# A change to a kernel

A Trainium2 kernel in Tile. Each change is traced through the code before it is run; then its result is given, and at the end why.

## The inputs

From the reference program:

~~~python
D_MODEL = 2048
BATCH = 1
SEQ = 256
DEPTH = 1
EPS = 1e-6
ROPE_THETA = 10000.0
Q_BLOCK = 128
MLA_HEADS = 8
MLA_Q_RANK = 768
MLA_KV_RANK = 512
MLA_NOPE = 128
MLA_ROPE = 64
MLA_V = 128
MLA_QK = MLA_NOPE + MLA_ROPE
DIFF_HEADS = 8
DIFF_HD = 64
DIFF_VD = 2 * DIFF_HD
PEER_HEADS = 8
PEER_NKEYS = 128
PEER_EXPERTS = PEER_NKEYS * PEER_NKEYS
PEER_QDIM = 256
PEER_HALF = PEER_QDIM // 2
PEER_TOPK = 16
PEER_CHUNK = 128
OFF_CQ = 0
OFF_CKV = OFF_CQ + MLA_Q_RANK
OFF_KR = OFF_CKV + MLA_KV_RANK
OFF_DQ = OFF_KR + MLA_ROPE
OFF_DK = OFF_DQ + DIFF_HEADS * 2 * DIFF_HD
OFF_DV = OFF_DK + DIFF_HEADS * 2 * DIFF_HD
OFF_GATE = OFF_DV + DIFF_HEADS * DIFF_VD
IN_COLS = OFF_GATE + 2 * D_MODEL
DEPTH_2 = 2
RET_HEADS = 4
RET_HEAD_DIM = D_MODEL // 2 // RET_HEADS
RET_WIDTH = RET_HEADS * RET_HEAD_DIM
CONV_WIDTH = D_MODEL - RET_WIDTH
CONV_K = 3
RET_CHUNK = 128
EVEN_IN = 4 * RET_WIDTH + 4 * CONV_WIDTH
ATTN_HEAD_DIM = 64
ATTN_Q_HEADS = D_MODEL // ATTN_HEAD_DIM
WINDOW = 128
def setup_inputs(seed=0):
    out = dict(first_inputs(seed))
    for name, value in second_inputs(seed + 1).items():
        if name != "x":
            out[name + "_2"] = value
    return out
def setup_inputs(seed=0):
    import zlib
    import numpy as np
    out = dict(_drawn_inputs(seed))
    spreads = {}
    factors = {'b_gate': 4.206,
     'g_cq': 5.305,
     'g_ckv': 3.95,
     'od_norm_w_2': 8.0,
     'od_q_norm_w_2': 8.0,
     'od_k_norm_w_2': 8.0,
     'od_sinks_2': 56.242}
    for name, (base, spread) in spreads.items():
        noise = np.random.default_rng([zlib.crc32(name.encode()), seed]).standard_normal(out[name].shape)
        drawn = base * np.exp(spread * noise) if base else spread * noise
        out[name] = __import__('jax').numpy.asarray(drawn.astype(out[name].dtype))
    for name, factor in factors.items():
        out[name] = (out[name] * factor).astype(out[name].dtype)
    return out
~~~

## The kernel

This version passes the check below. Parts that the changes do not touch are left out, as marked.

~~~python
import math
from collections import deque
from contextlib import ExitStack
import numpy as np
import concourse.bacc as bacc
import concourse.bass as bass
import concourse.tile as tile
from concourse import mybir
from concourse.bass_utils import run_bass_kernel_spmd
from concourse.masks import make_identity
F32 = mybir.dt.float32
F32R = mybir.dt.float32r
F16 = mybir.dt.float16
U32 = mybir.dt.uint32
AF = mybir.ActivationFunctionType
ALU = mybir.AluOpType
AX = mybir.AxisListType
PSUM = bass.MemoryType.PSUM
P = 128
T = 256
D = 2048
EPS = 1e-6
NEG = -1e30
LAMBDA_INIT = 0.8 - 0.6 * math.exp(-0.3 * 0)
GAINS = [("g_norm1", 16), ("g_cq", 6), ("g_ckv", 4), ("g_norm2", 16), ("g_final", 16),
         ("ev_norm", 16), ("od_norm", 16), ("g_subln", 1)]
GOFF = {}
_o = 0
for _n, _k in GAINS:
    GOFF[_n] = _o
    _o += _k
NGAIN = _o
LOOK = 3
VPE = 1024
class Builder:
    def __init__(self, tc, d, ctx):
        self.tc, self.nc, self.d, self.ctx = tc, tc.nc, d, ctx
        pool = lambda name, bufs, **kw: ctx.enter_context(tc.tile_pool(name=name, bufs=bufs, **kw))
        self.cst = pool("cst", 1)
        self.sl = pool("sl", 1)
        self.rawp = pool("rawp", 4)
        self.hip = pool("hip", 4)
        self.lop = pool("lop", 4)
        self.evp = pool("evp", 6)
        self.smp = pool("smp", 4)
        self.accp = pool("accp", 4, space=PSUM)
        self.trp = pool("trp", 2, space=PSUM)
        self.sdp = pool("sdp", 2, space=PSUM)
        self.queue = deque()
        self.hook = None
        self.tasks = []
        self.credit = 0.0
        self.now = 0
        self.seq = 0
        self.plan = []
        self.ready = {}
        self.nprep = 0
        self.ncons = 0
    def slot(self, tag, shape, dt=F32, name=None):
        return self.sl.tile(shape, dt, tag=tag, name=name or tag)
    def pair(self, tag, dt, name):
        t = self.slot(tag, [P, 32, T], dt, name=name)
        return t[:, 0:16], t[:, 16:32]
    def ev(self, shape=(P, 512), dt=F32):
        return self.evp.tile(list(shape), dt, tag="ev", name="ev")
    def at(self, shape=(P, 512), dt=F32):
        return self.atp.tile(list(shape), dt, tag="at", name="at")
    def acc(self):
        return self.accp.tile([P, 512], F32, tag="acc", name="acc")
    def tr(self):
        return self.trp.tile([P, 512], F32, tag="tr", name="tr")
    def sd(self):
        return self.sdp.tile([P, 512], F32, tag="sd", name="sd")
    def small(self, n, tag, dt=F32, bufs=None):
        return self.smp.tile([P, n], dt, tag=tag, name=tag, **({"bufs": bufs} if bufs else {}))
    def add_plan(self, w):
        nb, kc, _, kk, n = w.shape
        step = 2 if n <= 512 else 1
        for b in range(nb):
            for c in range(kc):
                for k0 in range(0, kk, step):
                    self.plan.append((w[b, c][:, k0:min(kk, k0 + step)], min(step, kk - k0), n))
    def prep(self, upto):
        nc = self.nc
        while self.nprep < min(upto, len(self.plan)):
            src, ks, n = self.plan[self.nprep]
            raw = self.rawp.tile([P, ks, n], F32, tag="raw", name="raw")
            nc.sync.dma_start(raw, src)
            hi = self.hip.tile([P, ks, n], F32R, tag="hi", name="hi")
            lo = self.lop.tile([P, ks, n], F32R, tag="lo", name="lo")
            nc.scalar.activation(hi, raw, AF.Copy)
            nc.vector.tensor_tensor(lo, raw, hi.bitcast(F32), op=ALU.subtract)
            self.ready[self.nprep] = [(hi[:, k], lo[:, k]) for k in range(ks)]
            self.nprep += 1
    def next_part(self):
        self.prep(self.ncons + 1 + LOOK)
        parts = self.ready.pop(self.ncons)
        self.ncons += 1
        return parts
    def spawn(self, gen, label=""):
        if gen is None:
            return
        self.seq += 1
        self.advance([gen, 0, self.seq, label, True], new=True)
    def later(self, fn, label=""):
        self.seq += 1
        self.queue.append((fn, self.seq, label))
    def advance(self, task, new=False):
        try:
            wait = next(task[0])
            task[1] = self.now + (wait or 1)
            if new:
                self.tasks.append(task)
        except StopIteration:
            if not new:
                self.tasks.remove(task)
    def tick(self, rate=0.0):
        self.now += 1
        for task in list(self.tasks):
            if task[1] <= self.now:
                self.advance(task)
        self.credit = min(self.credit + rate, 2.0)
        while self.credit >= 1.0 and self.queue:
            fn, seq, label = self.queue[0]
            if any(t[2] < seq and t[4] for t in self.tasks):
                break
            self.credit -= 1.0
            self.queue.popleft()
            self.advance([fn(), 0, seq, label, False], new=True)
    def settle(self):
        while any(t[4] for t in self.tasks):
            self.tick()
    def flush(self, label=None):
        busy = lambda: (any(label is None or t[3] == label for t in self.tasks)
                        or any(label is None or l == label for _, _, l in self.queue))
        while busy():
            self.tick(1.0)
    def dense(self, w, lhs, evac, rate=0.5):
        nc = self.nc
        nb, kc, _, kk, n = w.shape
        for b in range(nb):
            accs = [self.acc() for _ in range(2)]
            k = 0
            while k < kc * kk:
                if b == 0 and k >= (kc - 1) * kk:
                    self.settle()
                for wh, wl in self.next_part():
                    for t in range(2):
                        xh, xl = lhs(k, t)
                        o = accs[t][:, :n]
                        nc.tensor.matmul(o, xh, wh, start=(k == 0), stop=False)
                        nc.tensor.matmul(o, xh, wl, start=False, stop=False)
                        nc.tensor.matmul(o, xl, wh, start=False, stop=(k == kc * kk - 1))
                    k += 1
                self.tick(rate)
                if self.hook:
                    self.hook()
            for t in range(2):
                self.spawn(evac(b, t, accs[t][:, :n]))
# ... lines 160 to 173 left out
    def transpose4(self, row, n=4):
        ps = self.tr()
        for j in range(n):
            self.nc.tensor.transpose(ps[:, j * P:(j + 1) * P], row[:, j * P:(j + 1) * P], self.ident)
        return ps.rearrange("p (k t) -> p k t", t=P)[:, :n]
    def split_evac(self, ps, hi, lo, gain=None, scale=1.0, row_gain=None):
        nc = self.nc
        n = ps.shape[1]
# ... lines 182 to 192 left out
    def row_to_lhs(self, row, HI, LO, kt, t, n=4, gain=None, scale=1.0):
        ps = self.transpose4(row, n)
        s = slice(t * P, (t + 1) * P)
        self.split_evac(ps, HI[:, kt:kt + n, s], LO[:, kt:kt + n, s],
                        None if gain is None else gain[:, kt:kt + n], scale)
    def rope(self, u, H, half, cos, sin, out):
        nc = self.nc
        w = H * 2 * half
        v = lambda a: a.rearrange("p (h s d) -> p h s d", s=2, d=half)
        m1, m2 = self.at([P, w]), self.at([P, w])
        cb = cos.unsqueeze(1).to_broadcast([P, 2 * H, half])
        sb = sin.unsqueeze(1).to_broadcast([P, 2 * H, half])
        f = lambda a: a.rearrange("p (h d) -> p h d", d=half)
        nc.vector.tensor_tensor(f(m1), f(u), cb, op=ALU.mult)
        nc.vector.tensor_tensor(f(m2), f(u), sb, op=ALU.mult)
        self.rope_combine(m1, m2, half, out)
    def rope_combine(self, m1, m2, half, out):
        nc = self.nc
        v = lambda a: a.rearrange("p (h s d) -> p h s d", s=2, d=half)
        a, b = v(m1), v(m2)
        nc.vector.tensor_tensor(out[:, :, 0], a[:, :, 0], b[:, :, 1], op=ALU.subtract)
        nc.vector.tensor_tensor(out[:, :, 1], a[:, :, 1], b[:, :, 0], op=ALU.add)
    def softmax_bank(self, ps, nh, W, mask, scale, sink=None):
# ... lines 216 to 235 left out
        if sink is not None:
            es = self.small(nh, "sm_es")
            nc.vector.tensor_tensor(es, sink, nm, op=ALU.add)
            nc.scalar.activation(es, es, AF.Exp)
            nc.vector.tensor_tensor(sm, sm, es, op=ALU.add)
        rr = self.small(nh, "sm_r")
        nc.vector.reciprocal(rr, sm)
        return s, rr
    def p_transposed(self, p, n=4):
        flat = p.rearrange("p h w -> p (h w)")
        ps = self.tr()
        for j in range(n):
            self.nc.tensor.transpose(ps[:, j * P:(j + 1) * P], flat[:, j * P:(j + 1) * P], self.ident)
        pT = self.at([P, n, P])
        self.nc.scalar.activation(pT, ps.rearrange("p (k t) -> p k t", t=P)[:, :n], AF.Copy)
        return pT
    def load(self, tile_, src):
        self.nc.gpsimd.dma_start(tile_, src)
    def cload(self, name, shape, dt=F32, pool=None):
        t = (pool or self.cst).tile(shape, dt, tag=name, name=name)
        self.load(t, self.d[name])
        return t
    def bload(self, name, n, pool=None):
        t = (pool or self.cst).tile([P, n], F32, tag=name, name=name)
        self.load(t, self.d[name].to_broadcast([P, n]))
        return t
    def build(self):
        nc, d = self.nc, self.d
        for w in ("w_ckvq", "w_kr", "w_ukv", "w_uq", "w_dqkv", "w_gate", "w_oa", "w_out1", "w_qp"):
            if w == "w_oa":
                wa, wb = d["w_oa"], d["w_ob"]
                for b in range(4):
                    for ww in (wa, wb):
                        self.add_plan(ww[b:b + 1])
            else:
                self.add_plan(d[w])
        for w in ("ev_in", "ev_out", "od_in", "od_out"):
            self.add_plan(d[w])
        cst = self.cst
        self.mhalf = cst.tile([P, 8], F32, tag="mhalf", name="mhalf")
        nc.gpsimd.memset(self.mhalf, -0.5)
        self.ident = cst.tile([P, P], F32, tag="ident", name="ident")
        make_identity(nc, self.ident)
        wz = cst.tile([P, 512], F16, tag="wz", name="wz")
        nc.vector.memset(wz, 0.0)
        wp = self.sd()
        for _ in range(14):
            nc.tensor.matmul(wp, wz[:, :P], wz, start=True, stop=True)
        self.block1()
        self.peer()
        self.even()
        self.odd()
    def stat_sum(self, ss4, tag):
        out = self.cst.tile([P, 2], F32, tag=tag + "_ss", name=tag + "_ss")
        self.nc.vector.tensor_reduce(out, ss4, axis=AX.X, op=ALU.add)
        return out
    def block1(self):
        nc, d, cst = self.nc, self.d, self.cst
        ph = ExitStack()
        ppool = ph.enter_context(self.tc.tile_pool(name="ph1", bufs=1))
        self.atp = ph.enter_context(self.tc.tile_pool(name="at1", bufs=8))
        gains = cst.tile([P, NGAIN], F32, tag="gains", name="gains")
        nc.sync.dma_start(gains, d["gains"])
        G = lambda n: gains[:, GOFF[n]:GOFF[n] + dict(GAINS)[n]]
        self.G = G
        h1 = self.pair("A", F32R, "h1")
        h1h, h1l = h1
        xt_all = self.slot("B", [P, 16, T], name="xt")
# ... lines 304 to 313 left out
        ss1 = cst.tile([P, 2], F32, tag="ss1", name="ss1")
        xr = self.slot("D", [P, 2, D])
        nc.sync.dma_start(xr, d["x"])
        junk = self.slot("G", [P, 2, D], name="junk")
        for t in range(2):
            nc.scalar.activation(junk[:, t], xr[:, t], AF.Square, accum_out=ss1[:, t:t + 1])
        r1 = cst.tile([P, 2], F32, tag="r1", name="r1")
# ... lines 321 to 327 left out
        lq = ppool.tile([P, 4, 64], F32, tag="lq", name="lq")
        self.load(lq.rearrange("p a b -> p (a b)"), d["lambda_qk"].to_broadcast([P, 256]))
        lp = ppool.tile([P, 2, 64], F32, tag="lp", name="lp")
        lqv = lq.rearrange("p (a b) c -> p a b c", b=2)
        nc.vector.tensor_tensor(lp, lqv[:, :, 0], lqv[:, :, 1], op=ALU.mult)
        ls = ppool.tile([P, 2], F32, tag="ls", name="ls")
        nc.vector.tensor_reduce(ls, lp, axis=AX.X, op=ALU.add)
        nc.scalar.activation(ls, ls, AF.Exp)
        nlam = ppool.tile([P, 1], F32, tag="nlam", name="nlam")
# ... lines 337 to 341 left out
        cgain = cst.tile([P, 10], F32, tag="cgain", name="cgain")
        nc.vector.tensor_copy(cgain[:, 0:4], G("g_ckv"))
        nc.vector.tensor_copy(cgain[:, 4:10], G("g_cq"))
        ssl = cst.tile([P, 2, 3], F32, tag="ssl", name="ssl")
        rkv = cst.tile([P, 2], F32, tag="rkv", name="rkv")
        rq = cst.tile([P, 2], F32, tag="rq", name="rq")
# ... lines 348 to 351 left out
        def ev_lat(b, t, ps):
            row = self.ev()
            nc.scalar.activation(row, ps, AF.Copy, scale=r1[:, t:t + 1])
            j = self.ev()
            nc.scalar.activation(j, row, AF.Square, accum_out=ssl[:, t, b:b + 1])
            yield 2
            self.row_to_lhs(row, clh, cll, 4 * b, t, 4, cgain)
# ... lines 359 to 375 left out
        sq = cst.tile([P, 2], F32, tag="sq", name="sq")
        nc.vector.tensor_tensor(sq, ssl[:, :, 1], ssl[:, :, 2], op=ALU.add)
        self.rsqrt(rq, sq, 2, 768)
        def to_T(row, dst, n, t):
            tp = self.transpose4(row, n)
            nc.vector.tensor_copy(dst[:, :, t * P:(t + 1) * P], tp)
        def ev_ukv(b, t, ps):
            if b < 2:
                row = self.ev()
                nc.scalar.activation(row, ps, AF.Copy, scale=rkv[:, t:t + 1])
                yield 2
                to_T(row, knT[:, 4 * b:4 * b + 4], 4, t)
            else:
                nc.scalar.activation(vM[:, t, (b - 2) * 512:(b - 1) * 512], ps, AF.Copy, scale=rkv[:, t:t + 1])
        def ev_uq(b, t, ps):
            row = self.ev()
            nc.scalar.activation(row, ps, AF.Copy, scale=rq[:, t:t + 1])
            if b < 2:
                yield 2
                to_T(row, qnT[:, 4 * b:4 * b + 4], 4, t)
            else:
                rr = self.ev()
                self.rope(row, 8, 32, cos64[:, t], sin64[:, t],
                          rr.rearrange("p (h s d) -> p h s d", h=8, s=2))
                yield 2
                to_T(rr, qrT, 4, t)
# ... lines 402 to 405 left out
        def mla_unit(t, h0, nh):
            W = P * (t + 1)
# ... lines 408 to 435 left out
        dv = ppool.tile([P, 2, 1024], F32, tag="dv", name="dv")
        def ev_dqkv(b, t, ps):
            if b < 4:
                row = self.ev()
                nc.scalar.activation(row, ps, AF.Copy, scale=r1[:, t:t + 1])
                rr = self.ev()
                self.rope(row, 8, 32, cos64[:, t], sin64[:, t],
                          rr.rearrange("p (h s d) -> p h s d", h=8, s=2))
                yield 2
                to_T(rr, dqk[:, 4 * b:4 * b + 4], 4, t)
            else:
                nc.scalar.activation(dv[:, t, (b - 4) * 512:(b - 3) * 512], ps, AF.Copy, scale=r1[:, t:t + 1])
# ... lines 448 to 452 left out
        def diff_unit(t, h0, nh, first, last):
            W = P * (t + 1)
# ... lines 455 to 503 left out
        def ev_gate(b, t, ps):
            if t == 0:
                bg = ppool.tile([P, 512], F32, tag="bg", name="bg")
                self.load(bg, d["b_gate"][:, b * 512:(b + 1) * 512].to_broadcast([P, 512]))
                bgs[0] = bg
            dst = (ga if b < 4 else gb)[:, t, (b % 4) * 512:(b % 4 + 1) * 512]
            nc.vector.scalar_tensor_tensor(dst, ps, r1[:, t:t + 1], bgs[0], op0=ALU.mult, op1=ALU.add)
            nc.scalar.activation(dst, dst, AF.Tanh, scale=0.5)
# ... lines 512 to 514 left out
        oT = lambda o: (lambda k, t: (oTh[:, o + k, t * P:(t + 1) * P], oTl[:, o + k, t * P:(t + 1) * P]))
        xres = self.slot("D", [P, 2, D], name="xres")
        self.xres = xres
        self.load(xres, d["x"])
        for b in range(4):
            sl = slice(b * 512, (b + 1) * 512)
            def ev_a(_, t, ps, sl=sl):
                nc.vector.scalar_tensor_tensor(ga[:, t, sl], ga[:, t, sl], 1.0, ps, op0=ALU.add, op1=ALU.mult)
            def ev_b(_, t, ps, sl=sl, b=b):
                nc.vector.scalar_tensor_tensor(gb[:, t, sl], gb[:, t, sl], 1.0, ps, op0=ALU.add, op1=ALU.mult)
                nc.vector.tensor_tensor(ga[:, t, sl], ga[:, t, sl], gb[:, t, sl], op=ALU.add)
                yield 2
                self.row_to_lhs(ga[:, t, sl], mTh, mTl, 4 * b, t, 4, scale=0.5)
            self.dense(d["w_oa"][b:b + 1], oT(0), ev_a)
            self.dense(d["w_ob"][b:b + 1], oT(8), ev_b)
        h2h, h2l = self.pair("B", F32R, "h2")
        ss2 = cst.tile([P, 2, 4], F32, tag="ss2", name="ss2")
        def ev_out(b, t, ps):
            sl = slice(b * 512, (b + 1) * 512)
            nc.vector.tensor_tensor(xres[:, t, sl], ps, xres[:, t, sl], op=ALU.add)
            j = self.ev()
            nc.scalar.activation(j, xres[:, t, sl], AF.Square, accum_out=ss2[:, t, b:b + 1])
            yield 2
            self.row_to_lhs(xres[:, t, sl], h2h, h2l, 4 * b, t, 4, G("g_norm2"))
        mT = lambda k, t: (mTh[:, k, t * P:(t + 1) * P], mTl[:, k, t * P:(t + 1) * P])
        self.dense(d["w_out1"], mT, ev_out)
        self.h2 = lambda k, t: (h2h[:, k, t * P:(t + 1) * P], h2l[:, k, t * P:(t + 1) * P])
        s2 = self.stat_sum(ss2, "r2")
        self.r2 = cst.tile([P, 2], F32, tag="r2", name="r2")
        self.rsqrt(self.r2, s2, 2, D)
        ph.close()
    def peer(self):
        nc, d, cst = self.nc, self.d, self.cst
        ph = ExitStack()
        pp = ph.enter_context(self.tc.tile_pool(name="ph2", bufs=1))
        self.atp = ph.enter_context(self.tc.tile_pool(name="at2", bufs=3))
        dgp = ph.enter_context(self.tc.tile_pool(name="dgp", bufs=4))
        r2, xres = self.r2, self.xres
        sk = self.cload("skT", [P, 2, P], pool=pp)
        io = pp.tile([P, 16], F32, tag="io", name="io")
        nc.gpsimd.iota(io, [[1, 16]], base=0, channel_multiplier=0, allow_small_or_imprecise_dtypes=True)
        eidx = pp.tile([P, 2, P], U32, tag="eidx", name="eidx")
        gate = pp.tile([P, 2, P], F32, tag="gate", name="gate")
        dots = pp.tile([P, 2, P], F32, tag="dots", name="dots")
        wsl = pp.tile([P, 2, P], F32, tag="wsl", name="wsl")
        sc1 = pp.tile([P, 4, 512], F32, tag="sc1", name="sc1")
        hj = self.slot("A", [P, 8, D // 2], name="hj")
        hrow = hj[:, 0:4].rearrange("p (t a) c -> p t (a c)", t=2)
        gbc = hj[:, 4:6].rearrange("p a c -> p (a c)")
        junk = hj[:, 6].bitcast(F16)
        eq = hj[:, 7]
        nc.sync.dma_start(gbc, d["g_norm2"].to_broadcast([P, D]))
        for t in range(2):
            nc.vector.scalar_tensor_tensor(hrow[:, t], xres[:, t], r2[:, t:t + 1], gbc, op0=ALU.mult, op1=ALU.mult)
        gslot = self.slot("G", [P, 4, D], name="gslot")
        base = [gslot[:, i] for i in range(4)] + [gbc]
        free = deque(base)
        ready = [[0, 0], [0, 0]]
        def top16(vals, v, ix, tmp):
            nc.vector.max(v[:, 0:8], vals)
            nc.vector.max_index(ix[:, 0:8], v[:, 0:8], vals)
            nc.vector.match_replace(tmp, v[:, 0:8], vals, -3.0e38)
            nc.vector.max(v[:, 8:16], tmp)
            nc.vector.max_index(ix[:, 8:16], v[:, 8:16], tmp)
        def rt(n, tag, dt=F32):
            return pp.tile([P, n], dt, tag=tag, name=tag, bufs=2)
        def route(b, t, sc):
            sl = slice(32 * b, 32 * b + 32)
            V = rt(64, "rt_v").rearrange("p (h w s) -> p h w s", h=2, w=2)
            I = rt(64, "rt_i", U32).rearrange("p (h w s) -> p h w s", h=2, w=2)
            for j in range(4):
                tmp = self.at([P, P])
                top16(sc[:, j * P:(j + 1) * P], V[:, j // 2, j % 2], I[:, j // 2, j % 2], tmp)
                yield 1
            tab = rt(64, "rt_tab").rearrange("p (h w s) -> p h w s", h=2, w=2)
            nc.vector.tensor_copy(tab, I)
            nc.vector.tensor_scalar(tab[:, :, 0], tab[:, :, 0], float(P), None, op0=ALU.mult)
            cand = self.at([P, 2, 16, 16])
            nc.vector.tensor_tensor(cand, V[:, :, 0].unsqueeze(3).to_broadcast([P, 2, 16, 16]),
                                    V[:, :, 1].unsqueeze(2).to_broadcast([P, 2, 16, 16]), op=ALU.add)
            cs = rt(32, "rt_cs")
            ci = rt(32, "rt_ci", U32)
            for i in range(2):
                tmp = self.at([P, 256])
                s = slice(i * 16, (i + 1) * 16)
                top16(cand[:, i].rearrange("p a b -> p (a b)"), cs[:, s], ci[:, s], tmp)
                yield 1
            ab = rt(64, "rt_ab", U32).rearrange("p (k w) -> p k w", w=2)
            nc.vector.tensor_single_scalar(ab[:, :, 0], ci, 4, op=ALU.logical_shift_right)
            nc.vector.tensor_single_scalar(ab[:, :, 1], ci, 15, op=ALU.bitwise_and)
            f = rt(64, "rt_f").rearrange("p (k w) -> p k w", w=2)
            nc.vector.tensor_copy(f, ab)
            q = eq.rearrange("p (k w a) -> p k w a", w=2, a=16)
            nc.vector.tensor_tensor(q.rearrange("p k w a -> p (k w) a"),
                                    f.rearrange("p k w -> p (k w)").unsqueeze(2).to_broadcast([P, 64, 16]),
                                    io.unsqueeze(1).to_broadcast([P, 64, 16]), op=ALU.is_equal)
            yield 1
            q4 = eq.rearrange("p (h s a) -> p h s a", h=2, s=16)
            nc.vector.tensor_tensor(q4, q4, tab.rearrange("p h w s -> p h (w s)").unsqueeze(2).to_broadcast([P, 2, 16, 32]),
                                    op=ALU.mult)
            e = rt(32, "rt_e")
            nc.vector.tensor_reduce(e, eq.rearrange("p (k a) -> p k a", a=32), axis=AX.X, op=ALU.add)
            nc.vector.tensor_copy(eidx[:, t, sl], e)
            ready[t][0] = 32 * b + 32
            yield 1
            gv = gate[:, t, sl].rearrange("p (h s) -> p h s", s=16)
            c = cs.rearrange("p (h s) -> p h s", s=16)
            nc.vector.tensor_tensor(gv, c, c[:, :, 0:1].to_broadcast([P, 2, 16]), op=ALU.subtract)
            nc.scalar.activation(gate[:, t, sl], gate[:, t, sl], AF.Exp)
            s2 = self.small(2, "s2")
            nc.vector.tensor_reduce(s2, gv, axis=AX.X, op=ALU.add)
            nc.vector.reciprocal(s2, s2)
            nc.vector.tensor_tensor(gv, gv, s2.unsqueeze(2).to_broadcast([P, 2, 16]), op=ALU.mult)
            ready[t][1] = 32 * b + 32
        def ev_qp(b, t, ps):
            row = self.ev()
            nc.scalar.activation(row, ps, AF.Copy, scale=r2[:, t:t + 1])
            yield 1 + t
            tp = self.transpose4(row)
            qT = self.at([P, 4, P])
            nc.scalar.activation(qT, tp, AF.Copy)
            yield 1
            ps = self.sd()
            for j in range(4):
                nc.tensor.matmul(ps[:, j * P:(j + 1) * P], qT[:, j], sk[:, j % 2], start=True, stop=True)
            if t == 0:
                yield from route(b, t, ps)
            else:
                nc.scalar.activation(sc1[:, b], ps, AF.Copy)
        ss3 = cst.tile([P, 2, 4], F32, tag="ss3", name="ss3")
        fgain = cst.tile([P, 16], F32, tag="fgain", name="fgain")
        nc.vector.tensor_tensor(fgain, self.G("g_final"), self.G("ev_norm"), op=ALU.mult)
        self.h3 = []
        def after_v(b, t):
            h3 = self.h3[0]
            sl = slice(b * 512, (b + 1) * 512)
            j = self.ev()
            nc.scalar.activation(j, xres[:, t, sl], AF.Square, accum_out=ss3[:, t, b:b + 1])
            yield 2
            self.row_to_lhs(xres[:, t, sl], h3[:, t, 0], h3[:, t, 1], 4 * b, 0, 4, fgain)
        def gather(table, t, k):
            g = free.popleft()
            nc.gpsimd.indirect_dma_start(
                out=g, out_offset=None, in_=d[table],
                in_offset=bass.IndirectOffsetOnAxis(ap=eidx[:, t, k:k + 1], axis=0))
            return g
        todo = [(t, k) for t in range(2) for k in range(P)]
        st = {"issue": 0, "dot": 0, "acc": None, "prev": None}
        held = {}
        def can(i):
            return i < len(todo) and todo[i][1] < ready[todo[i][0]][0]
        def fill():
            while free and can(st["issue"] // 2):
                i, which = st["issue"] // 2, st["issue"] % 2
                held[i, which] = gather(("expert_u", "expert_v")[which], *todo[i])
                st["issue"] += 1
        def vsum(i, g):
            t, k = todo[i]
            w = wsl[:, t, k:k + 1]
            if k == 0:
                st["acc"] = [self.acc() for _ in range(2)]
            dg = dgp.tile([P, P], F32, tag="dg", name="dg")
            nc.scalar.activation(dg, self.ident, AF.Copy, scale=w)
            for n in range(2):
                nc.tensor.matmul(st["acc"][n], dg, g[:, n * 512:(n + 1) * 512], start=(k == 0), stop=(k == P - 1))
            nc.vector.scalar_tensor_tensor(xres[:, t, VPE:], g[:, VPE:], w, xres[:, t, VPE:], op0=ALU.mult, op1=ALU.add)
            free.append(g)
            if k == P - 1:
                if t == 0:
                    self.h3.append(self.slot("B", [P, 2, 2, 16, P], F32R, name="h3"))
                for n in range(2):
                    c = slice(n * 512, (n + 1) * 512)
                    nc.vector.tensor_tensor(xres[:, t, c], st["acc"][n], xres[:, t, c], op=ALU.add)
                for b in range(4):
                    self.spawn(after_v(b, t))
        def step():
            fill()
            i = st["dot"]
            if (i, 0) not in held:
                return
            t, k = todo[i]
            if k >= ready[t][1]:
                return
            gu = held.pop((i, 0))
            o = slice(k, k + 1)
            nc.vector.tensor_tensor_reduce(junk, gu, hrow[:, t], 1.0, 0.0, op0=ALU.mult, op1=ALU.add,
                                           accum_out=dots[:, t, o])
            nc.scalar.activation(wsl[:, t, o], dots[:, t, o], AF.Gelu_apprx_tanh)
            nc.scalar.activation(wsl[:, t, o], wsl[:, t, o], AF.Copy, scale=gate[:, t, o])
            free.append(gu)
            st["dot"] += 1
            if st["prev"] is not None:
                vsum(st["prev"], held.pop((st["prev"], 1)))
            st["prev"] = i
            fill()
        n = [0]
        def hook():
            n[0] += 1
            if n[0] % 2 == 0:
                step()
        self.hook = hook
        self.dense(d["w_qp"], self.h2, ev_qp, rate=0.0)
        self.hook = None
        late = [(b, 1) for b in range(4)]
        while st["dot"] < len(todo):
            if late and st["dot"] >= 20 and not any(x[3] == "late" for x in self.tasks) and ready[0][1] == P:
                b, t = late.pop(0)
                self.spawn(route(b, t, sc1[:, b]), "late")
            self.tick()
            step()
            if st["dot"] == len(todo) - 12:
                self.prep(self.ncons + 1 + LOOK)
        vsum(st["prev"], held.pop((st["prev"], 1)))
        self.flush()
        s3 = self.stat_sum(ss3, "r3")
        self.r3 = cst.tile([P, 2], F32, tag="r3", name="r3")
        self.rsqrt(self.r3, s3, 2, D)
        ph.close()
    def even(self):
        nc, d, cst = self.nc, self.d, self.cst
        ph = ExitStack()
        pp = ph.enter_context(self.tc.tile_pool(name="ph3", bufs=1))
        self.atp = ph.enter_context(self.tc.tile_pool(name="at3", bufs=5))
        xres = self.xres
        h3t = self.h3[0]
        gfj = self.slot("A", [P, 3, D], name="gfj")
        gf, junk = gfj[:, 0], gfj[:, 1:3]
        self.load(gf, d["g_final"].to_broadcast([P, D]))
        ssy = cst.tile([P, 2], F32, tag="ssy", name="ssy")
        for t in range(2):
            nc.vector.scalar_tensor_tensor(xres[:, t], xres[:, t], self.r3[:, t:t + 1], gf, op0=ALU.mult, op1=ALU.mult)
            nc.scalar.activation(junk[:, t], xres[:, t], AF.Square, accum_out=ssy[:, t:t + 1])
        ry = cst.tile([P, 2], F32, tag="ry", name="ry")
        rr = cst.tile([P, 2], F32, tag="rr", name="rr")
        rh = cst.tile([P, 2], F32, tag="rh", name="rh")
        self.rsqrt(ry, ssy, 2, D)
        nc.vector.tensor_tensor(rr, ry, self.r3, op=ALU.mult)
        nc.vector.tensor_scalar(rh, rr, 0.5, None, op0=ALU.mult)
        cos = self.cload("cos256", [P, 2, P], pool=pp)
        sin = self.cload("sin256", [P, 2, P], pool=pp)
        decT = self.cload("decT", [P, 4, P], pool=pp)
        qdec = self.cload("qdec", [P, 4, P], pool=pp)
        kdec = self.cload("kdec", [P, 4], pool=pp)
        cw = self.cload("convw", [P, 8, 3], pool=pp)
        qkv = self.slot("G", [P, 32, T], name="qkv")
        qT, kT = qkv[:, 0:8], qkv[:, 8:16]
        vs = qkv[:, 16:32].rearrange("p (a b) t -> p a (b t)", a=4)
        vr, sg = vs[:, 0:2], vs[:, 2:4]
        kd = pp.tile([P, 1024], F32, tag="kd", name="kd")
        zT = pp.tile([P, 4, T + 2], F32, tag="zT", name="zT")
# ... lines 765 to 767 left out
        def silu2(ps, t):
            th = self.ev()
            nc.scalar.activation(th, ps, AF.Tanh, scale=rh[:, t:t + 1])
            nc.vector.tensor_scalar(th, th, 1.0, None, op0=ALU.add)
            return th
# ... lines 773 to 823 left out
        def ev_in(b, t, ps):
# ... lines 825 to 848 left out
            else:
# ... lines 850 to 854 left out
                elif kind == 1:
# ... lines 856 to 860 left out
                    c = pp.tile([P, 4, P], F32, tag="cv", name="cv", bufs=2)
# ... lines 862 to 888 left out
        ss4 = cst.tile([P, 2, 4], F32, tag="ss4", name="ss4")
        def ev_out(b, t, ps):
            sl = slice(b * 512, (b + 1) * 512)
            nc.vector.tensor_tensor(xres[:, t, sl], ps, xres[:, t, sl], op=ALU.add)
            j = self.ev()
            nc.scalar.activation(j, xres[:, t, sl], AF.Square, accum_out=ss4[:, t, b:b + 1])
            yield 2
            self.row_to_lhs(xres[:, t, sl], h4h, h4l, 4 * b, t, 4, self.G("od_norm"))
# ... lines 897 to 900 left out
        self.r4 = cst.tile([P, 2], F32, tag="r4", name="r4")
        self.rsqrt(self.r4, s4, 2, D)
        ph.close()
    def odd(self):
        nc, d, cst = self.nc, self.d, self.cst
        ph = ExitStack()
        pp = ph.enter_context(self.tc.tile_pool(name="ph4", bufs=1))
        self.atp = ph.enter_context(self.tc.tile_pool(name="at4", bufs=9))
        xres, r4 = self.xres, self.r4
        rh = cst.tile([P, 2], F32, tag="rh4", name="rh4")
# ... lines 911 to 913 left out
        for n in ("q", "k"):
            w = self.bload(n + "_norm", 64, pool=pp)
            tb = pp.tile([P, 2, 2, 2, 32], F32, tag=n + "tab", name=n + "tab")
# ... lines 917 to 924 left out
        kT = pp.tile([P, 4, T], F32, tag="kTo", name="kTo")
        vo = pp.tile([P, 2, 256], F32, tag="vo", name="vo")
        masks = self.masks
        maskO = {0: masks[:, 1], 1: masks[:, 2:4].rearrange("p a b -> p (a b)")}
        qrs = pp.tile([P, 2, 32], F32, tag="qrs", name="qrs")
# ... lines 930 to 947 left out
        def att_unit(g, t, h0, nh):
            W = P * (t + 1)
# ... lines 950 to 1012 left out
        def ev_out(b, t, ps):
            sl = slice(b * 512, (b + 1) * 512)
            o = self.ev()
            nc.vector.tensor_tensor(o, ps, xres[:, t, sl], op=ALU.add)
            nc.sync.dma_start(d["out_0_dram"][t * P:(t + 1) * P, sl], o)
        oT = lambda k, t: (oh[:, k, t * P:(t + 1) * P], ol[:, k, t * P:(t + 1) * P])
        self.dense(d["od_out"], oT, ev_out)
        ph.close()
def pack(w, n=512, kk=4):
    k, m = w.shape
    kc = k // (P * kk)
    return np.ascontiguousarray(w.reshape(kc, kk, P, m // n, n).transpose(3, 0, 2, 1, 4))
def chan(a):
    return np.ascontiguousarray(a.reshape(-1, P).T)
def consts():
    f = np.float32
    out = {}
    pos = np.arange(T, dtype=f)
    for d, key in ((64, "64"), (256, "256")):
        inv = (f(10000.0) ** (-np.arange(0, d, 2, dtype=f) / f(d))).astype(f)
        ang = (pos[:, None] * inv[None, :]).astype(f)
        lay = lambda a: np.ascontiguousarray(a.astype(f).reshape(2, P, d // 2).transpose(1, 0, 2))
        out["cos" + key] = lay(np.cos(ang))
        out["sin" + key] = lay(np.sin(ang))
# ... lines 1037 to 1040 left out
    lg = np.log(1.0 - 2.0 ** (-5.0 - np.arange(4)))
    diff = (i[None, :] - i[:, None]).astype(np.float64)
    dec = np.where(diff[:, None, :] >= 0, np.exp(lg[None, :, None] * np.maximum(diff[:, None, :], 0)), 0.0)
    out["decT"] = np.ascontiguousarray((dec / 16.0).astype(f))
    out["qdec"] = np.ascontiguousarray(np.broadcast_to(np.exp(lg[:, None] * (i[None, :] + 1.0)), (P, 4, P)).astype(f))
    out["kdec"] = np.ascontiguousarray((np.exp(lg[None, :] * (127.0 - i[:, None])) / 16.0).astype(f))
    return out
def arrange(a):
    a = {k: np.asarray(v) for k, v in a.items()}
    x = a["x"][0]
    o = {}
    o["xT"] = np.ascontiguousarray(x.T.reshape(16, P, T).transpose(1, 0, 2))
    o["x"] = np.ascontiguousarray(x.reshape(2, P, D).transpose(1, 0, 2))
    o["gains"] = np.concatenate([chan(a["g_norm1"][0]), chan(a["g_cq"][0]), chan(a["g_ckv"][0]), chan(a["g_norm2"][0]),
                                 chan(a["g_final"]), chan(a["ev_norm_w_2"][0]), chan(a["od_norm_w_2"][0]),
                                 chan(a["g_subln"][0])], axis=1)
    w = a["w_in"][0]
    cq, ckv, kr, rest = 768, 512, 64, 1344
    o["w_ckvq"] = pack(np.concatenate([w[:, cq:cq + ckv], w[:, :512]], 1))
    o["w_kr"] = pack(np.concatenate([w[:, 512:768], w[:, 1280:1344]], 1), n=320)
    o["w_dqkv"] = pack(w[:, rest:rest + 3072])
    o["w_gate"] = pack(w[:, rest + 3072:])
    uq = a["w_uq"][0].reshape(768, 8, 192)
    o["w_uq"] = pack(np.concatenate([uq[:, :, :128].reshape(768, 1024), uq[:, :, 128:].reshape(768, 512)], 1), kk=3)
    ukv = a["w_ukv"][0].reshape(512, 8, 256)
    o["w_ukv"] = pack(np.concatenate([ukv[:, :, :128].reshape(512, 1024), ukv[:, :, 128:].reshape(512, 1024)], 1))
    o["w_oa"] = pack(a["w_o_mla"][0])
    o["w_ob"] = pack(a["w_o_diff"][0])
    o["w_out1"] = pack(a["w_out"][0])
    o["w_qp"] = pack(a["w_q_peer"][0])
    o["skT"] = np.ascontiguousarray(a["sub_keys"][0].transpose(2, 0, 1))
    o["expert_u"] = a["expert_u"][0]
    o["expert_v"] = a["expert_v"][0]
    o["g_norm2"] = a["g_norm2"][0][None]
    e = a["ev_w_in_2"][0]
    cols = [np.arange(i * 1024, (i + 1) * 1024) for i in (0, 1, 2, 3)]
    for h in range(2):
        for i in (6, 5, 4, 7):
            cols.append(np.arange(i * 1024 + h * 512, i * 1024 + (h + 1) * 512))
    o["ev_in"] = pack(e[:, np.concatenate(cols)])
    o["ev_out"] = pack(a["ev_w_out_2"][0])
    o["convw"] = np.ascontiguousarray(a["ev_conv_w_2"][0].reshape(3, 8, P).transpose(2, 1, 0))
    e = a["od_w_in_2"][0]
    o["od_in"] = pack(np.concatenate([e[:, 2048:2560], e[:, :2048], e[:, 2560:]], 1))
    o["od_out"] = pack(a["od_w_out_2"][0])
    o["b_gate"] = a["b_gate"][0][None]
    o["lambda_qk"] = a["lambda_qk"][0].reshape(1, 256)
    o["g_final"] = a["g_final"][None]
    o["q_norm"] = a["od_q_norm_w_2"]
    o["k_norm"] = a["od_k_norm_w_2"]
    o["sinks"] = a["od_sinks_2"]
    o.update(consts())
    return {k: np.ascontiguousarray(v) for k, v in o.items()}
def build(ins):
    nc = bacc.Bacc("TRN2", target_bir_lowering=False, num_devices=1)
    d = {n: nc.dram_tensor(n, v.shape, mybir.dt.from_np(v.dtype), kind="ExternalInput").ap() for n, v in ins.items()}
    d["out_0_dram"] = nc.dram_tensor("out_0_dram", [T, D], F32, kind="ExternalOutput").ap()
    with tile.TileContext(nc) as tc, ExitStack() as ctx:
        Builder(tc, d, ctx).build()
    return nc
def kernel(**inputs):
    ins = arrange(inputs)
    nc = build(ins)
    r = run_bass_kernel_spmd(nc, [ins], core_ids=[0])
    return np.asarray(r.results[0]["out_0_dram"]).reshape(1, T, D)
~~~

## The check

Each version is built for the chip and then run in the instruction-level simulator with its race detector on. The run must end, and the outputs must be finite and agree with the reference within bounds. A version can fail by a data race, a semaphore race, a deadlock, NaN or inf, wrong values, a read of memory that it has not written, or a refusal by the build. The simulator fills memory that was never written with NaN and refuses most reads of bytes that still belong to an earlier tile. Tile gives a tile its slot at its first write; tiles of one tag take their slots in the order in which the code first writes them, while other ready work may be reordered; a deadlock over slots is found when the kernel is built. The race detector takes semaphore waits and drains, with what follows from them, as order. Queue order serves between TensorE's matmuls and transposes, except in the row-tile case below; on another engine it does not order a compute instruction's write after an earlier compute instruction's read, whatever the distance. It also counts as data races, when nothing orders them, two engines on one PSUM bank and 32-partition quadrant, reads included; two matmuls from different row tiles of one tiling mode into one bank and quadrant; and two Pool instructions in which different Q7 cores both read or both write the same 16 partitions, the cores being counted from each operand's start partition. A wait on an engine's compute instruction covers its earlier compute instructions. Most reads of SBUF or PSUM bytes last written under another tensor's name are refused, padding included.

## Change 1, to the kernel above

~~~diff
--- before.py
+++ after.py
@@ -31,7 +31,7 @@
     _o += _k
 NGAIN = _o
 LOOK = 3
-VPE = 1024
+VLAG = 36
 class Builder:
     def __init__(self, tc, d, ctx):
         self.tc, self.nc, self.d, self.ctx = tc, tc.nc, d, ctx
@@ -39,8 +39,7 @@
         self.cst = pool("cst", 1)
         self.sl = pool("sl", 1)
         self.rawp = pool("rawp", 4)
-        self.hip = pool("hip", 4)
-        self.lop = pool("lop", 4)
+        self.hlp = pool("hlp", 4)
         self.evp = pool("evp", 6)
         self.smp = pool("smp", 4)
         self.accp = pool("accp", 4, space=PSUM)
@@ -82,12 +81,12 @@
                     self.plan.append((w[b, c][:, k0:min(kk, k0 + step)], min(step, kk - k0), n))
     def prep(self, upto):
         nc = self.nc
-        while self.nprep < min(upto, len(self.plan)):
+        while self.nprep < min(upto, self.limit, len(self.plan)):
             src, ks, n = self.plan[self.nprep]
             raw = self.rawp.tile([P, ks, n], F32, tag="raw", name="raw")
             nc.sync.dma_start(raw, src)
-            hi = self.hip.tile([P, ks, n], F32R, tag="hi", name="hi")
-            lo = self.lop.tile([P, ks, n], F32R, tag="lo", name="lo")
+            hl = self.hlp.tile([P, 2, ks, n], F32R, tag="hl", name="hl")
+            hi, lo = hl[:, 0], hl[:, 1]
             nc.scalar.activation(hi, raw, AF.Copy)
             nc.vector.tensor_tensor(lo, raw, hi.bitcast(F32), op=ALU.subtract)
             self.ready[self.nprep] = [(hi[:, k], lo[:, k]) for k in range(ks)]
@@ -269,6 +268,7 @@
                         self.add_plan(ww[b:b + 1])
             else:
                 self.add_plan(d[w])
+        self.limit = len(self.plan)
         for w in ("ev_in", "ev_out", "od_in", "od_out"):
             self.add_plan(d[w])
         cst = self.cst
@@ -548,16 +548,18 @@
         ph = ExitStack()
         pp = ph.enter_context(self.tc.tile_pool(name="ph2", bufs=1))
         self.atp = ph.enter_context(self.tc.tile_pool(name="at2", bufs=3))
-        dgp = ph.enter_context(self.tc.tile_pool(name="dgp", bufs=4))
         r2, xres = self.r2, self.xres
         sk = self.cload("skT", [P, 2, P], pool=pp)
+        vmask = self.cload("vmask", [P, 8, 32], pool=pp)
         io = pp.tile([P, 16], F32, tag="io", name="io")
         nc.gpsimd.iota(io, [[1, 16]], base=0, channel_multiplier=0, allow_small_or_imprecise_dtypes=True)
         eidx = pp.tile([P, 2, P], U32, tag="eidx", name="eidx")
+        eidv = pp.tile([P, 2, P], U32, tag="eidv", name="eidv")
         gate = pp.tile([P, 2, P], F32, tag="gate", name="gate")
         dots = pp.tile([P, 2, P], F32, tag="dots", name="dots")
-        wsl = pp.tile([P, 2, P], F32, tag="wsl", name="wsl")
-        sc1 = pp.tile([P, 4, 512], F32, tag="sc1", name="sc1")
+        ef = pp.tile([P, 2, P], F32, tag="ef", name="ef")
+        nc.vector.memset(dots, 0.0)
+        nc.vector.memset(ef, 0.0)
         hj = self.slot("A", [P, 8, D // 2], name="hj")
         hrow = hj[:, 0:4].rearrange("p (t a) c -> p t (a c)", t=2)
         gbc = hj[:, 4:6].rearrange("p a c -> p (a c)")
@@ -567,9 +569,9 @@
         for t in range(2):
             nc.vector.scalar_tensor_tensor(hrow[:, t], xres[:, t], r2[:, t:t + 1], gbc, op0=ALU.mult, op1=ALU.mult)
         gslot = self.slot("G", [P, 4, D], name="gslot")
-        base = [gslot[:, i] for i in range(4)] + [gbc]
-        free = deque(base)
-        ready = [[0, 0], [0, 0]]
+        sc1 = gslot[:, 3].rearrange("p (b c) -> p b c", b=4)
+        free = deque([(gslot[:, i], False) for i in range(3)] + [(gbc, False)])
+        ready = [0, 0]
         def top16(vals, v, ix, tmp):
             nc.vector.max(v[:, 0:8], vals)
             nc.vector.max_index(ix[:, 0:8], v[:, 0:8], vals)
@@ -578,6 +580,12 @@
             nc.vector.max_index(ix[:, 8:16], v[:, 8:16], tmp)
         def rt(n, tag, dt=F32):
             return pp.tile([P, n], dt, tag=tag, name=tag, bufs=2)
+        def spread(dst, src, b, copy):
+            tp = self.tr()
+            nc.tensor.transpose(tp[:, :P], src, self.ident)
+            tv = tp[32 * b:32 * b + 32, :P].rearrange("p (i m) -> p m i", m=4)
+            for m in range(4):
+                copy(dst[32 * m:32 * m + 32], tv[:, m])
         def route(b, t, sc):
             sl = slice(32 * b, 32 * b + 32)
             V = rt(64, "rt_v").rearrange("p (h w s) -> p h w s", h=2, w=2)
@@ -612,20 +620,19 @@
             q4 = eq.rearrange("p (h s a) -> p h s a", h=2, s=16)
             nc.vector.tensor_tensor(q4, q4, tab.rearrange("p h w s -> p h (w s)").unsqueeze(2).to_broadcast([P, 2, 16, 32]),
                                     op=ALU.mult)
-            e = rt(32, "rt_e")
-            nc.vector.tensor_reduce(e, eq.rearrange("p (k a) -> p k a", a=32), axis=AX.X, op=ALU.add)
-            nc.vector.tensor_copy(eidx[:, t, sl], e)
-            ready[t][0] = 32 * b + 32
+            nc.vector.tensor_reduce(ef[:, t, sl], eq.rearrange("p (k a) -> p k a", a=32), axis=AX.X, op=ALU.add)
+            nc.vector.tensor_copy(eidx[:, t, sl], ef[:, t, sl])
             yield 1
             gv = gate[:, t, sl].rearrange("p (h s) -> p h s", s=16)
             c = cs.rearrange("p (h s) -> p h s", s=16)
             nc.vector.tensor_tensor(gv, c, c[:, :, 0:1].to_broadcast([P, 2, 16]), op=ALU.subtract)
             nc.scalar.activation(gate[:, t, sl], gate[:, t, sl], AF.Exp)
+            spread(eidv[:, t, sl], ef[:, t], b, nc.vector.tensor_copy)
             s2 = self.small(2, "s2")
             nc.vector.tensor_reduce(s2, gv, axis=AX.X, op=ALU.add)
             nc.vector.reciprocal(s2, s2)
             nc.vector.tensor_tensor(gv, gv, s2.unsqueeze(2).to_broadcast([P, 2, 16]), op=ALU.mult)
-            ready[t][1] = 32 * b + 32
+            ready[t] = 32 * b + 32
         def ev_qp(b, t, ps):
             row = self.ev()
             nc.scalar.activation(row, ps, AF.Copy, scale=r2[:, t:t + 1])
@@ -652,61 +659,92 @@
             nc.scalar.activation(j, xres[:, t, sl], AF.Square, accum_out=ss3[:, t, b:b + 1])
             yield 2
             self.row_to_lhs(xres[:, t, sl], h3[:, t, 0], h3[:, t, 1], 4 * b, 0, 4, fgain)
-        def gather(table, t, k):
-            g = free.popleft()
-            nc.gpsimd.indirect_dma_start(
-                out=g, out_offset=None, in_=d[table],
-                in_offset=bass.IndirectOffsetOnAxis(ap=eidx[:, t, k:k + 1], axis=0))
-            return g
-        todo = [(t, k) for t in range(2) for k in range(P)]
-        st = {"issue": 0, "dot": 0, "acc": None, "prev": None}
-        held = {}
-        def can(i):
-            return i < len(todo) and todo[i][1] < ready[todo[i][0]][0]
+        seq = []
+        for j in range(256 + VLAG):
+            if j < 256:
+                seq.append(("u", j))
+            if j >= VLAG:
+                seq.append(("v", j - VLAG))
+        st = {"issue": 0, "use": 0, "acc": None, "keep": True, "gone": 0}
+        held, lws, pair = {}, {}, []
+        def vpos(v):
+            t, b, r = v // P, v // 32 % 4, v % 32
+            return t, b, r // 4, r % 4
         def fill():
-            while free and can(st["issue"] // 2):
-                i, which = st["issue"] // 2, st["issue"] % 2
-                held[i, which] = gather(("expert_u", "expert_v")[which], *todo[i])
+            while free and st["issue"] < len(seq):
+                kind, j = seq[st["issue"]]
+                if kind == "u":
+                    t, k = j // P, j % P
+                    if k >= ready[t]:
+                        return
+                    table, ix = "expert_u", eidx[:, t, k:k + 1]
+                else:
+                    t, b, i, q = vpos(j)
+                    c = 32 * b + 8 * q + i
+                    table, ix = "expert_v", eidv[:, t, c:c + 1]
+                g = free.popleft()
+                nc.gpsimd.indirect_dma_start(out=g[0], out_offset=None, in_=d[table],
+                                             in_offset=bass.IndirectOffsetOnAxis(ap=ix, axis=0))
+                held[kind, j] = g
                 st["issue"] += 1
-        def vsum(i, g):
-            t, k = todo[i]
-            w = wsl[:, t, k:k + 1]
-            if k == 0:
-                st["acc"] = [self.acc() for _ in range(2)]
-            dg = dgp.tile([P, P], F32, tag="dg", name="dg")
-            nc.scalar.activation(dg, self.ident, AF.Copy, scale=w)
-            for n in range(2):
-                nc.tensor.matmul(st["acc"][n], dg, g[:, n * 512:(n + 1) * 512], start=(k == 0), stop=(k == P - 1))
-            nc.vector.scalar_tensor_tensor(xres[:, t, VPE:], g[:, VPE:], w, xres[:, t, VPE:], op0=ALU.mult, op1=ALU.add)
-            free.append(g)
-            if k == P - 1:
+        def give(g):
+            if st["keep"] or not g[1]:
+                free.append(g)
+            else:
+                st["gone"] += 1
+        def weights(t, b):
+            sl = slice(32 * b, 32 * b + 32)
+            nc.scalar.activation(dots[:, t, sl], dots[:, t, sl], AF.Gelu_apprx_tanh)
+            nc.vector.tensor_tensor(dots[:, t, sl], dots[:, t, sl], gate[:, t, sl], op=ALU.mult)
+            yield 1
+            wT = self.small(32, "wT", bufs=2)
+            spread(wT, dots[:, t], b, lambda o, i: nc.scalar.activation(o, i, AF.Copy))
+            lw = pp.tile([P, 4, 8, 32], F32, tag="lw", name="lw", bufs=2)
+            nc.vector.tensor_tensor(lw, vmask.unsqueeze(1).to_broadcast([P, 4, 8, 32]),
+                                    wT.rearrange("p (g i) -> p g i", g=4).unsqueeze(3).to_broadcast([P, 4, 8, 32]), op=ALU.mult)
+            lws[t, b] = lw
+        def use_u(j):
+            t, k = j // P, j % P
+            g = held.pop(("u", j))
+            nc.vector.tensor_tensor_reduce(junk, g[0], hrow[:, t], 1.0, 0.0, op0=ALU.mult, op1=ALU.add,
+                                           accum_out=dots[:, t, k:k + 1])
+            give(g)
+            if k % 32 == 31:
+                self.spawn(weights(t, k // 32))
+        def use_v(v):
+            pair.append(v)
+            if len(pair) < 2:
+                return
+            gs = [held.pop(("v", x)) for x in pair]
+            if v % P == 1:
+                st["acc"] = [self.acc() for _ in range(4)]
+            for n in range(4):
+                for x, g in zip(pair, gs):
+                    t, b, i, q = vpos(x)
+                    nc.tensor.matmul(st["acc"][n][32 * q:32 * q + 32], lws[t, b][:, q, i], g[0][:, n * 512:(n + 1) * 512],
+                                     start=(x % P < 4), stop=(x % P >= P - 4))
+            pair.clear()
+            for g in gs:
+                give(g)
+            if v % P == P - 1:
+                t = v // P
                 if t == 0:
                     self.h3.append(self.slot("B", [P, 2, 2, 16, P], F32R, name="h3"))
-                for n in range(2):
+                for n in range(4):
                     c = slice(n * 512, (n + 1) * 512)
                     nc.vector.tensor_tensor(xres[:, t, c], st["acc"][n], xres[:, t, c], op=ALU.add)
-                for b in range(4):
-                    self.spawn(after_v(b, t))
+                    self.spawn(after_v(n, t))
         def step():
             fill()
-            i = st["dot"]
-            if (i, 0) not in held:
-                return
-            t, k = todo[i]
-            if k >= ready[t][1]:
-                return
-            gu = held.pop((i, 0))
-            o = slice(k, k + 1)
-            nc.vector.tensor_tensor_reduce(junk, gu, hrow[:, t], 1.0, 0.0, op0=ALU.mult, op1=ALU.add,
-                                           accum_out=dots[:, t, o])
-            nc.scalar.activation(wsl[:, t, o], dots[:, t, o], AF.Gelu_apprx_tanh)
-            nc.scalar.activation(wsl[:, t, o], wsl[:, t, o], AF.Copy, scale=gate[:, t, o])
-            free.append(gu)
-            st["dot"] += 1
-            if st["prev"] is not None:
-                vsum(st["prev"], held.pop((st["prev"], 1)))
-            st["prev"] = i
-            fill()
+            while st["use"] < len(seq):
+                kind, j = seq[st["use"]]
+                if (kind, j) not in held or (kind == "v" and vpos(j)[:2] not in lws):
+                    return
+                (use_u if kind == "u" else use_v)(j)
+                st["use"] += 1
+                fill()
+                if kind == "v" or j < VLAG:
+                    return
         n = [0]
         def hook():
             n[0] += 1
@@ -715,16 +753,28 @@
         self.hook = hook
         self.dense(d["w_qp"], self.h2, ev_qp, rate=0.0)
         self.hook = None
-        late = [(b, 1) for b in range(4)]
-        while st["dot"] < len(todo):
-            if late and st["dot"] >= 20 and not any(x[3] == "late" for x in self.tasks) and ready[0][1] == P:
-                b, t = late.pop(0)
-                self.spawn(route(b, t, sc1[:, b]), "late")
+        for _ in range(4):
+            free.append((self.hlp.tile([P, D], F32, tag="hl", name="hg"), True))
+        late = [0, 1, 2, 3]
+        while st["use"] < len(seq):
+            if st["use"] >= 20 and ready[0] == P and not any(x[3] == "late" for x in self.tasks):
+                if late:
+                    b = late.pop(0)
+                    self.spawn(route(b, 1, sc1[:, b]), "late")
+                elif ready[1] == P and sc1 is not None:
+                    free.append((gslot[:, 3], False))
+                    sc1 = None
             self.tick()
             step()
-            if st["dot"] == len(todo) - 12:
+            if st["keep"] and st["use"] >= len(seq) - 16:
+                st["keep"] = False
+                for g in [g for g in free if g[1]]:
+                    free.remove(g)
+                    st["gone"] += 1
+            if st["gone"] == 4:
+                st["gone"] = 0
+                self.limit = len(self.plan)
                 self.prep(self.ncons + 1 + LOOK)
-        vsum(st["prev"], held.pop((st["prev"], 1)))
         self.flush()
         s3 = self.stat_sum(ss3, "r3")
         self.r3 = cst.tile([P, 2], F32, tag="r3", name="r3")
@@ -1044,6 +1094,11 @@
     out["decT"] = np.ascontiguousarray((dec / 16.0).astype(f))
     out["qdec"] = np.ascontiguousarray(np.broadcast_to(np.exp(lg[:, None] * (i[None, :] + 1.0)), (P, 4, P)).astype(f))
     out["kdec"] = np.ascontiguousarray((np.exp(lg[None, :] * (127.0 - i[:, None])) / 16.0).astype(f))
+    vm = np.zeros((4, 32, 8, 32), f)
+    for m in range(4):
+        for i_ in range(8):
+            vm[m, :, i_, 4 * i_ + m] = 1.0
+    out["vmask"] = vm.reshape(P, 8, 32)
     return out
 def arrange(a):
     a = {k: np.asarray(v) for k, v in a.items()}
~~~

### Trace

1. The diff, hunk by hunk.
   - `VPE` goes and `VLAG = 36` comes.
   - `hip` and `lop` become `hlp`, tag "hl", 4 slots, tile `[P, 2, ks, n]`.
   - `prep` gains `self.limit`, set after `w_qp` is planned.
   - `peer` drops `dgp`, `wsl`, `rt_e` and the separate `sc1`. It adds `vmask`, `eidv`, `ef` and memsets of `dots` and `ef`. `sc1` becomes `gslot[:, 3]`.
   - `spread` transposes into a `tr` bank and copies quadrants. `route` writes `ef`, `eidx`, `eidv`.
   - `seq`, `fill`, `give`, `weights`, `use_u`, `use_v`, `step` replace the old gather loop. Four `acc` banks hold the sums.
   - After the dense call, four `[P, D]` tiles of tag "hl" become gather buffers, later retired. `consts` adds `vmask`.

2. The merged weight tile. At ks=2, n=512 it takes 2·2·512·4 = 8192 bytes, times 4 slots 32 KiB, as the two old pools took together. `hi, lo = hl[:, 0], hl[:, 1]` are disjoint. ScalarE writes `hi`, VectorE writes `lo` after reading it. `next_part` preps up to `ncons + 4`; no part's matmuls need a later part's tile, and tiles of one tag take their slots in the order in which the code first writes them, while other ready work may be reordered. No slot cycle.

3. Space in `peer`. Removed: 2048 + 1024 + 8192 + 256 = 11520 bytes. Added: `vmask`, `eidv`, `ef` 3072 and `lw` 2·4096 = 8192, together 11264. `wT` adds 2·128 bytes to `smp`, which lives in all phases. The growth elsewhere is that 256 bytes, and the full total cannot be formed.

4. Index layout. `tv = tp[32b:32b+32, :P]` viewed `p m i` with token = 4i+m, and `dst[32m:32m+32]` takes `tv[:, m]`. So partition 32m+s, column i, holds slot 32b+s of token 4i+m, i = 0..31. In `use_v`, `vpos(v)` gives i = r//4 and q = r%4; `fill` takes column `32*b + 8*q + i`, token 4(8q+i)+m = 32q+4i+m. `lw[p, q, i, c]` is `vmask[p, i, c]` times `wT[p, 8q+i]`, nonzero at c = 4i+m. The matmul writes partitions 32q+c, token 32q+4i+m. They agree. First trip v=0: b=0, i=0, q=0, column 0, tokens 0-3. Middle v=77: b=2, r=13, i=3, q=1, column 75, tokens 44-47. Last v=127: b=3, i=7, q=3, column 127, tokens 124-127. Each token gets all 32 slots of each b once.

5. PSUM flags. `start=(x % P < 4)` is true for v = 0..3, the first matmul of q = 0..3. Would the start for q=1 wipe q=0? The Trainium skill's PSUM page says first_mm clears the bank on the quadrants the output touches, and each q is its own quadrant with exactly 32 partitions. `stop` falls on v=124..127. All operands span K = 128 from partition 0, so the row tile is the same throughout; outputs differ only in column tile, starts 0/32/64/96, which the TensorE page lists as legal. Closed.

6. Do four held `acc` banks deadlock with `dense`, which holds two of the same four? `w_qp` has nb=4 and 8 parts per b, so 32 hook calls and 16 steps. In `step`, `if kind == "v" or j < VLAG: return` allows one u per step below 36, hence at most 16 uses inside the dense call. The first v comes after u 36. So no v accumulator is written until the dense call is over and the last evacuations, whose first instruction reads the bank at spawn, are emitted. For t=1, new banks are asked for at v=129, after the four adds of t=0 at v=127. Closed by the 16-step count.

7. Written before read. `spread` transposes all 128 columns of `ef[:, t]` and `dots[:, t]`, though only block b is wanted. Are unwritten columns NaN into the transpose? Both memsets cover `[P, 2, P]`, so they are zero or finite. `eidv` columns of a block are filled by four copies over all 128 partitions, and `ready[t]` is set after that. A v gather has no check of its own, but v = j−36 follows u j in `seq`, and u j needed `k < ready[t]`; across t=1 all of t=0 is ready. `wT` is likewise filled in four quadrants. Copies moving a quadrant are ScalarE or VectorE reads of PSUM, with 32-aligned starts; SBUF writes of U32 and F32 are legal. Indices stay at most 16383, exact in fp32.

8. `weights` timing. It is spawned at u 32b+31; its second half comes a tick later. `step` refuses a v when `vpos(j)[:2] not in lws`. `lw` has two slots: block b+2 is made at u 32b+95, when v has reached 32b+58 or so, past block b. The in-place Gelu and multiply on `dots` touch a finished 32-column block; later u writes other columns. Closed.

9. `sc1` in `gslot[:, 3]`. `free` starts with three parts of `gslot` and `gbc`, so no gather lands there early. It joins `free` only when `late` is empty, no "late" task runs and `ready[1] == P`, after the last `route` reader is emitted. `sc1[:, 3]` is written 3 ticks after ev_qp(3, 1) starts, well before late routing, which needs `ready[0] == P`. It is the same tile, so no foreign name.

10. The borrowed "hl" slots. Would old weight parts keep them? `self.limit` stops planning at the end of `w_qp`, so all earlier hl tiles are consumed by then. The four are appended in creation order to a FIFO and popped in that order, so first writes follow. At `use >= 496` `keep` is cleared, those in `free` are removed and counted, the others counted in `give`. Later `hl` tiles come only at `gone == 4`, after every accessor of the four is in the code. If the last is given at use 512, the check still runs in that same iteration, so `prep` cannot be left limited. The remaining five buffers let gathers finish: issue order equals use order, and `pair` holds one at most. No empty-loop stall.

11. The result path. Four adds put all 2048 columns of the sum into `xres[:, t]`, each before its `after_v(n, t)`, which squares that slice. The old half on VectorE is gone with its split, so nothing is counted twice. `vmask` enters `ins` by `o.update(consts())`, reshaped from (4, 32, 8, 32) with partition 32m+s, matching `[P, 8, 32]`; the printed part of `consts` shows it.

12. Weighing. No fault was followed to a failure. The riskiest new access is the reuse of "hl" slots by gathers and then by weights, closed by `if st["gone"] == 4` before the raised limit; next the four-bank accumulator, closed by the 16-step count. Residual doubt lies in the builder's acceptance of column tiles at 96 and in 256 bytes of space. The forecast is a pass.

Verdict before the run: it passes the check (chance of passing: 80 in 100).

### Result

The version passed the check. It also gave the right result on a Trainium2 chip.

## Why change 1 passed

A near version deadlocked:

~~~text
DeadlockException: Deadlock detected!
Tile gfj_9383 (needed by I-9384, InstDMACopy from kernel.py::252) is waiting for a slot of tag 'A' of pool 'sl' (bufs=1); all of that tag's slots are held by hj_5123.
Tile hg_6020 (needed by I-6038, InstDMACopy from kernel.py::685) is waiting for a slot of tag 'hl' of pool 'hlp' (bufs=4); all of that tag's slots are held by hg_6019, hl_5933, hl_5967, hl_5990.
Tile raw_9486 (needed by I-9487, InstDMACopy from kernel.py::87) is waiting for a slot of tag 'raw' (without tag= or offset=, a tile's tag is its name) of pool 'rawp' (bufs=4); all of that tag's slots are held by raw_9241, raw_9435, raw_9452, raw_9469.
[cut]
~~~

From that version to this one:

~~~diff
--- before.py
+++ after.py
@@ -82,5 +82,5 @@
     def prep(self, upto):
         nc = self.nc
-        while self.nprep < min(upto, len(self.plan)):
+        while self.nprep < min(upto, self.limit, len(self.plan)):
             src, ks, n = self.plan[self.nprep]
             raw = self.rawp.tile([P, ks, n], F32, tag="raw", name="raw")
@@ -269,4 +269,5 @@
             else:
                 self.add_plan(d[w])
+        self.limit = len(self.plan)
         for w in ("ev_in", "ev_out", "od_in", "od_out"):
             self.add_plan(d[w])
@@ -773,4 +774,5 @@
             if st["gone"] == 4:
                 st["gone"] = 0
+                self.limit = len(self.plan)
                 self.prep(self.ncons + 1 + LOOK)
         self.flush()
~~~

The place most easily broken is the loan of weight slots to gathers. After the dense call the loop `for _ in range(4)` creates four `hg` tiles of tag "hl", whose pool has 4 slots. They all get slots only if no prepared weight part is left unconsumed.

`next_part` calls `self.prep(self.ncons + 1 + LOOK)`, so without a bound it would also prepare the first three parts of `ev_in` while `w_qp` is consumed. Those are read only in `even`, after `peer`.

The near version shows this. `hg_6020` waits while the slots are held by `hg_6019`, `hl_5933`, `hl_5967` and `hl_5990`: one gather tile and three `hl` tiles, as many as `LOOK`. `gfj` behind it waits for `hj_5123`, and `raw_9486` is stuck likewise. Those waits are likely consequences.

`self.limit = len(self.plan)`, placed before the last four weights are planned, with the bound in `prep`, stops preparation at the end of `w_qp`. The limit is lifted at `if st["gone"] == 4`, when all four borrowed tiles have had their last use; without lifting it `even` would find no part (not run).

The rule is that a slot is freed only after its tile's last use, read or write; the message names the tiles that hold the slots.

The trace in hindsight. The forecast was right. Step 10 decided it: it asks "Would old weight parts keep them?" and closes it with `self.limit`, the very line the near version lacks; it also checks that the limit is raised once the four are retired. Step 12 names the `gone` test as the closing line; step 10 supplies the other half. Recounted: 11520 bytes removed and 11264 added, 16 steps in the dense call, 512 entries in `seq`, 496 as the retirement point. No step's conclusion is false, but step 10 words one thing wrongly: `self.limit` stops preparation at the end of `w_qp`, not planning, since the plan goes on to the last four weights. The pass settles the two doubts of step 12, the column tile at 96 and the 256 bytes; the chip run bears out the first for hardware.

To carry over. When a change lends a prefetch pool's slots to another use, count the tiles that lookahead has prepared but whose readers come after the loan, and check that preparation is bounded before the loan and released only after the last borrowed tile's last use.
